# A change to a kernel

A Trainium2 kernel in raw Bass. Each change is traced through the code before it is run; then its result is given, and at the end why.

## The inputs

From the reference program:

~~~python
D_MODEL = 1024
BATCH = 1
SEQ = 512
DEPTH = 1
ROPE_THETA = 500000.0
EPS = 1e-6
Q_BLOCK = 128
NEG = -1e30
MLA_HEADS = 8
MLA_NOPE = 64
MLA_ROPE = 32
MLA_QK = MLA_NOPE + MLA_ROPE
MLA_V = 64
MLA_Q_LORA = 768
MLA_KV_LORA = 256
NSA_HEADS = 8
NSA_KV_GROUPS = 2
NSA_REP = NSA_HEADS // NSA_KV_GROUPS
NSA_HEAD = 64
NSA_ROT = NSA_HEAD // 4
CMP_LEN = 32
CMP_STRIDE = 16
CMP_HIDDEN = 256
SEL_LEN = 64
SEL_TOP = 8
SEL_Q_BLOCK = 64
WINDOW = 256
N_NSA_BRANCH = 3
FORCE_BONUS = 1e4
KV_W = NSA_KV_GROUPS * NSA_HEAD
N_BRANCH = 2
D_FF = -(-8 * D_MODEL // (3 * 256)) * 256
N_MOD = 6
IN_SIZES = (MLA_Q_LORA, MLA_KV_LORA, MLA_ROPE, NSA_HEADS * NSA_HEAD,
            KV_W, KV_W, KV_W, KV_W, KV_W, KV_W,
            NSA_HEADS * N_NSA_BRANCH, D_MODEL, D_MODEL)
D_IN = sum(IN_SIZES)
DEPTH_2 = 2
HEAD_DIM = 64
N_HEADS = D_MODEL // HEAD_DIM
N_HEADS_A = N_HEADS // 4
N_HEADS_B = N_HEADS // 4
N_HEADS_C = N_HEADS - N_HEADS_A - N_HEADS_B
WIDTH_A = N_HEADS_A * HEAD_DIM
def setup_inputs(seed=0):
    out = dict(first_inputs(seed))
    for name, value in second_inputs(seed + 1).items():
        if name != "x":
            out[name + "_2"] = value
    return out
def setup_inputs(seed=0):
    import zlib
    import numpy as np
    out = dict(_drawn_inputs(seed))
    spreads = {}
    factors = {'norm1_gain': 8.0,
     'mla_q_a_gain': 8.0,
     'mla_kv_a_gain': 8.0,
     'mla_q_gain': 8.0,
     'mla_k_gain': 8.0,
     'nsa_q_gain': 8.0,
     'nsa_kc_gain': 8.0,
     'nsa_ks_gain': 8.0,
     'nsa_kw_gain': 8.0,
     'cmp_pos_k': 8.0,
     'cmp_w1_k': 3.048,
     'cmp_w2_k': 3.172,
     'cmp_pos_v': 4.097,
     'norm2_gain': 7.092,
     'g_mix_2': 2.992,
     'lambda_k1_2': 4.108,
     'lambda_q2_2': 2.84,
     'g_diff_2': 42.848,
     'g_ffn_2': 7.945,
     'conv_b_2': 15.498,
     'g_final_2': 22.924}
    for name, (base, spread) in spreads.items():
        noise = np.random.default_rng([zlib.crc32(name.encode()), seed]).standard_normal(out[name].shape)
        drawn = base * np.exp(spread * noise) if base else spread * noise
        out[name] = __import__('jax').numpy.asarray(drawn.astype(out[name].dtype))
    for name, factor in factors.items():
        out[name] = (out[name] * factor).astype(out[name].dtype)
    return out
~~~

## The kernel

This version passes the check below. Parts that the changes do not touch are left out, as marked.

~~~python
import math
from contextlib import ExitStack
import numpy as np
import concourse.bass as bass
from concourse import mybir
D_MODEL, SEQ = 1024, 512
P = 128
KD = D_MODEL // P
TT = SEQ // P
LAYERS = 2
MLA_HEADS, MLA_NOPE, MLA_ROPE, MLA_V = 8, 64, 32, 64
MLA_QK = MLA_NOPE + MLA_ROPE
# ... lines 13 to 39 left out
OPERAND = {"M1": "A11", "M5": "S1", "M4": "A22", "M6": "S2", "M2": "A12", "M3": "S4", "M7": "S3"}
RING = 8
class Products:
    def __init__(self, n_slabs):
        self.order = []
        for n in range(n_slabs + 1):
# ... lines 46 to 49 left out
            if n < n_slabs - 1:
                self.order += [("M6", n), ("M2", n), ("M3", n), ("M7", n)]
            if n == n_slabs - 1:
                self.order += [("M6", n), ("M3", n), ("M7", n), ("M2", n)]
# ... lines 54 to 56 left out
        self.before, held = [], {}
# ... lines 58 to 60 left out
        self.after = {before: j for j, before in enumerate(self.before) if before is not None}
# ... lines 62 to 73 left out
SEVEN = ("M1", "M5", "M6", "M2", "M3", "M7", "M4")
class PairCounts:
# ... lines 76 to 94 left out
    def low(self, n, what):
# ... lines 96 to 98 left out
        return self.pool_lows + 4 * n + {"M1": 1, "M6": 2, "M2": 3, "M7": 4}[what]
# ... lines 100 to 106 left out
IN_ORDER = ("M1", "M2", "M4", "M5", "M6", "M3", "M7")
FORM = {"M4": 3, "M5": 2, "M6": 0, "M7": 1}
class InputCounts:
    def __init__(self, layer):
        self.layer = layer
# ... lines 112 to 124 left out
    def low(self, n, what):
        if what in ("M1", "M2", "M4", "M7"):
            return self.pool_lows + 4 * n + ("M1", "M2", "M4", "M7").index(what) + 1
# ... lines 128 to 134 left out
for _name, _n in (("norm1", KD), ("norm2", KD), ("q_a", Q_LORA // P), ("kv_a", KV_LORA // P),
                  ("mix", LAYERS * KD), ("ffn", LAYERS * KD), ("final", KD), ("ada_b", N_ADA),
# ... lines 137 to 156 left out
def build(nc, xT_d, slabs_d, ada_d, c_d, cols_d, rows_d, consts_d, strips_d, pos_d, cpos_d,
# ... lines 158 to 162 left out
    with ctx:
# ... lines 164 to 181 left out
        small = sb("small", [P, 64])
# ... lines 183 to 256 left out
        t3 = at("t3", 49152, [P, KD + 1, SEQ])
        f_hi = at("f_hi", 0, [P, KD, SEQ], f32r)
        f_lo = at("f_lo", 16384, [P, KD, SEQ], f32r)
# ... lines 260 to 287 left out
        ys_hi = [at(f"ys_hi{i}", 81920 + 8192 * i, [P, 4, 256], f32r) for i in range(4)]
        ys_lo = [at(f"ys_lo{i}", 86016 + 8192 * i, [P, 4, 256], f32r) for i in range(4)]
# ... lines 290 to 299 left out
        PS = ctx.enter_context(nc.psum_tensor("PS", [P, 8, 512], f32))
# ... lines 301 to 312 left out
        def col(name, i=0, n=1):
            a = COLS[name][0]
            return cols[:, a + i:a + i + n]
# ... lines 316 to 320 left out
        halves, quarters = small[:, 32:34], small[:, 34:38]
        q_gain, q_cols, group_mask = small[:, 40:41], small[:, 42:44], small[:, 44:46]
        eps_c = small[:, 0:1]
        norm1_b = small[:, 48:56]
        lam_c = small[:, 2:3]
# ... lines 326 to 338 left out
        x_ready, sq_ready, mean_ready, root_ready = sem("x_ready"), sem("sq_ready"), sem("mean_ready"), sem("root_ready")
# ... lines 340 to 386 left out
        in_formed, xt_sum, xt_pool, xt_hi = sem("in_formed"), sem("xt_sum"), sem("xt_pool"), sem("xt_hi")
# ... lines 388 to 449 left out
        def _(sp):
# ... lines 451 to 519 left out
            for k in range(0, KD, 2):
                sp.wait_ge(part_ready, first + k + 2)
                sp.dma_start(out_d[:, k:k + 2, :], t3[:, k:k + 2, :]).then_inc(stored, 16)
            sp.wait_ge(stored, 16 * KD // 2)
        @block.gpsimd
        def _(pool):
# ... lines 526 to 551 left out
            def layer_low(layer, ct):
                b11, b12, b21, b22 = (t3[:, k:k + 4, q:q + 256] for k in (0, 4) for q in (0, 256))
                x1, x2, x3, x4 = x_sums
# ... lines 555 to 566 left out
                nc.gpsimd.tensor_tensor(x3[:], b22, b12, ALU.subtract).then_inc(part_ready, 1)
# ... lines 568 to 570 left out
                for n in range(PAIRS):
                    if n == 0:
                        for what in ("M1", "M6", "M2"):
                            low(n, what).then_inc(op_pool_low, 1)
                    pool.wait_ge(hi_done, ct.whole_hi + 2 * n + 1)
                    nc.gpsimd.tensor_tensor(w_lo[:, v, 0:1024], raw[:, v, 0:1024], w_hi[:, v, 0:1024].bitcast(f32),
                                            ALU.subtract)
                    low(n, "M7").then_inc(op_pool_low, 1)
                    pool.wait_ge(w_summed, ct.sums + 4 * n + 4)
                    low(n, "M4").then_inc(slab_split, 1)
                    pool.wait_ge(op_dve_low, ct.low(n, "V"))
                    pool.drain().then_inc(slab_split, 1)
                    if n + 1 < PAIRS:
                        for what in ("M1", "M6", "M2"):
                            low(n + 1, what).then_inc(op_pool_low, 1)
                for a, b in ((0, 512), (512, 1024), (1024, 1536), (1536, 2048)):
                    pool.wait_ge(op_hi, ct.highs + 7 * PAIRS + (1 if b < 2048 else 2))
                    last = nc.gpsimd.tensor_tensor(w_lo[:, g, a:b], raw[:, g, a:b], w_hi[:, g, a:b].bitcast(f32),
                                                   ALU.subtract)
                last.then_inc(slab_split, 1)
                own.skipped += 1
                whole_low(ct.up + N_UP + 1, PIECE)
                return ct.up + N_UP + 2
            def input_low(ct):
                def low(n, what):
                    pool.wait_ge(op_hi, ct.high(n, what))
                    return nc.gpsimd.tensor_tensor(in_ring(w_lo, ct, n, what), in_operand(ct, what),
                                                   in_ring(w_hi, ct, n, what).bitcast(f32), ALU.subtract)
                x3 = in_sums[FORM["M7"]]
                pool.wait_ge(in_formed, KD * (ct.layer + 1))
                nc.gpsimd.tensor_tensor(x3[:], in_form[:, 4:8, 256:512], in_form[:, 0:4, 256:512], ALU.subtract
                                        ).then_inc(xt_pool, 1)
                def release(n):
                    pool.wait_ge(w_summed, ct.sums + 4 * n + 4)
                    pool.drain().then_inc(slab_split, 1)
                for n in range(IN_HALVED):
                    low(n, "M1").then_inc(op_pool_low, 1)
# ... lines 608 to 621 stand in the diff
                    for half in (0, 1):
                        c = slice(1024 * half, 1024 * half + 1024)
                        pool.wait_ge(op_hi, ct.highs + 7 * IN_HALVED + 2 * s + half + 1)
                        last = nc.gpsimd.tensor_tensor(w_lo[:, slot, c], raw[:, slot, c], w_hi[:, slot, c].bitcast(f32),
                                                       ALU.subtract)
                    last.then_inc(slab_split, 1)
                own.skipped += 2 * IN_HALVED + 2
                return ct.base + N_IN2
            def halved_low():
                for j, (what, n) in enumerate(PRODUCTS.order):
                    name = OPERAND[what]
                    if name in ("S1", "S4"):
                        continue
                    if name == "A22":
                        pool.wait_ge(w_summed, 4 * n + 4)
                    pool.wait_ge(op_hi, j + 1)
                    nc.gpsimd.tensor_tensor(ring_slot(w_lo, j), operand(j), ring_slot(w_hi, j).bitcast(f32), ALU.subtract
                                            ).then_inc(slab_split if name == "A22" else op_pool_low, 1)
                own.skipped += HALVED + 1
            def split_first(n):
                pool.wait_ge(slab_loaded[n], 16)
                cuts = [slice(a, a + PIECE) for a in range(0, SLAB, PIECE)]
                def low(j):
                    pool.wait_ge(piece_hi, 4 * n + j + 1)
                    nc.gpsimd.tensor_tensor(w_lo[:, n, cuts[j]], raw[:, n, cuts[j]], w_hi[:, n, cuts[j]].bitcast(f32),
                                            ALU.subtract).then_inc(piece_split, 1)
                for j in range(4):
                    nc.gpsimd.tensor_tensor(w_hi[:, n, cuts[j]], raw[:, n, cuts[j]], zero[:, 0:PIECE], ALU.add
                                            ).then_inc(piece_hi, 1)
                    if j > 0:
                        low(j - 1)
                pool.drain().then_inc(hi_done, 1)
                low(3)
                pool.drain().then_inc(slab_split, 1)
            def heads_by(x, inv):
                for t in range(TT):
                    nc.gpsimd.tensor_tensor(x[:, t], x[:, t], inv[:, MLA_HEADS * t:MLA_HEADS * t + MLA_HEADS].unsqueeze(2)
# ... lines 659 to 675 left out
            def mla_heads():
# ... lines 677 to 692 left out
                inv = stats[:, 176:208].rearrange("p (t h) -> p t h", t=TT).unsqueeze(3)
                for t in (0, 2):
                    nc.gpsimd.tensor_tensor(kv_x[:, t:t + 2, :, MLA_NOPE:MLA_QK],
                                            k_pe[:, t:t + 2].to_broadcast([P, 2, MLA_HEADS, MLA_ROPE]),
                                            inv[:, t:t + 2].to_broadcast([P, 2, MLA_HEADS, MLA_ROPE]), ALU.mult)
# ... lines 698 to 748 left out
        class Place:
            def __init__(self):
                self.meets = self.slab = self.drain = self.norms = self.bank = 0
                self.tile = self.value = self.map = self.pair = self.acopies = self.dcopies = 0
                self.turn = self.turn_a = self.turn_d = self.part = self.ffn = self.conv = 0
# ... lines 754 to 834 left out
        def key_range(job, j):
            lo = max(0, j - 2) if job["window"] else 0
            return lo, j - lo + 1
# ... lines 838 to 913 left out
        def turn_split(src, hi, lo, n, gains=None):
            return [(lambda tt, i=i: src(tt, i), hi[:, i, :], lo[:, i, :], gains[i] if gains else None)
                    for i in range(n)]
        c_splits = turn_split(lambda tt, i: z[:, 2, tt, 128 * i:128 * i + 128] if i < 4
                              else z[:, 3, tt, 128 * (i - 4):128 * (i - 4) + 128], c_hi, c_lo, 8,
                              [col("q_a", i) for i in range(6)] + [col("kv_a", i) for i in range(2)])
# ... lines 920 to 923 left out
        def _(pe):
# ... lines 925 to 930 left out
            def norm(t, residual=True, warm=16):
                ks = (3, 5, 6, 7) if residual else range(KD)
                for k in ks:
                    if residual and k < 6:
                        pe.wait_ge(pair_ready, at_.pairs + 1)
                        at_.pairs += 1
                    else:
                        pe.wait_ge(sq_ready, KD * at_.norms + k + 1)
                    last = nc.tensor.matmul(PS[:, 0, :], mean_w, t[:, k, :], start=not residual and k == 0,
                                            stop=k == ks[-1])
                last.then_inc(mean_ready, 1)
                at_.norms += 1
                for _ in range(warm):
                    nc.tensor.matmul(PS[:, 7 if residual else 3, 0:256], ident, causal[:, 0:256], start=True, stop=True)
# ... lines 945 to 955 left out
            def slab_tokens(slot, hi, lo, k0, nk, n, banks, halves, start, stop, ready=None,
# ... lines 957 to 959 left out
                for k in range(nk):
                    if ready:
                        ready(k0 + k)
                    for tt in range(TT):
# ... lines 964 to 966 left out
                        for hf in range(halves):
                            last = three(PS[:, (banks + halves * tt + hf) % 8, 0:w], hi[:, k0 + k, ts], lo[:, k0 + k, ts],
# ... lines 969 to 986 left out
            def input_halves(ct, t, inside):
# ... lines 988 to 1000 left out
                def product(n, what):
                    if what in ("M1", "M2", "M4", "M7"):
# ... lines 1003 to 1024 left out
                    if what in ("M6", "M3", "M7"):
                        pe.wait_ge(snapped, ct.snap(n, {"M6": "M1", "M3": "M5", "M7": "M6"}[what]))
                    bank, first = in_bank(n, what), what in ("M1", "M2", "M4", "M5")
                    wh, wl = in_ring(w_hi, ct, n, what), in_ring(w_lo, ct, n, what)
                    for i in (0, 1):
                        out = PS[:, bank, 256 * i:256 * i + 256]
                        for k in range(4):
                            ts = slice(128 * i, 128 * i + 128)
                            if what in FORM:
                                xh, xl = ys_hi[FORM[what]][:, k, ts], ys_lo[FORM[what]][:, k, ts]
                            else:
                                k0, q0 = {"M1": (0, 0), "M2": (4, 0), "M3": (4, 256)}[what]
                                ts = slice(q0 + 128 * i, q0 + 128 * i + 128)
                                xh, xl = f_hi[:, k0 + k, ts], f_lo[:, k0 + k, ts]
# ... lines 1039 to 1042 left out
                    last.then_inc(slab_used if what in ("M4", "M7") else op_used, 1)
                for s in (0, 1):
                    pe.wait_ge(slab_split, base + s + 1)
                    slab_tokens((base + s) % 2, f_hi, f_lo, 4 * s, 4, 512, 0, 1, s == 0, s == 1, ready,
# ... lines 1047 to 1050 left out
                for s in (0, 1):
                    pe.wait_ge(slab_split, base + N_IN2 - 1 + s)
                    slab_tokens((base + s) % 2, f_hi, f_lo, 4 * s, 4, 512, 4, 1, s == 0, s == 1, None,
# ... lines 1054 to 1077 left out
            def project(hi, lo, n, ready, bank_ready=None, after=None, by_bank=1, first=0):
                for s in range(first, n):
                    pe.wait_ge(slab_split, at_.slab + 1)
                    slab_features(at_.slab % 2, 2, 1024, lambda k: hi[:, 2 * s + k, :], lambda k: lo[:, 2 * s + k, :],
# ... lines 1082 to 1106 left out
            def moving_half(what, k):
                if what in ("M1", "M2", "M3"):
                    k0, q0 = {"M1": (0, 0), "M2": (4, 0), "M3": (4, 256)}[what]
                    return (f_hi[:, k0 + k, q0:q0 + 256], f_lo[:, k0 + k, q0:q0 + 256])
                i = {"M5": 0, "M6": 1, "M7": 2, "M4": 3}[what]
                return xs_hi[i][:, k, :], xs_lo[i][:, k, :]
            def up_halves():
                ready = part_waits()
                for half in (0, 1):
                    for u in (0, 1):
                        n = at_.slab + 2 * half + u
                        feature_slab_fill(n % 2, 2 * half + u, n, f_hi, f_lo, ready if half == u == 0 else None,
                                          plain_first)
                for j, (what, n) in enumerate(PRODUCTS.order):
# ... lines 1121 to 1127 left out
                    if n == 0 and what in ("M5", "M6", "M7", "M4"):
                        pe.wait_ge(part_low, at_.part + {"M5": 1, "M6": 3, "M7": 2, "M4": 4}[what])
# ... lines 1130 to 1144 left out
                    if what in ("M6", "M3", "M7"):
                        pe.wait_ge(snapped, 3 * n + {"M6": 1, "M3": 2, "M7": 3}[what])
# ... lines 1147 to 1157 left out
            def feature_slab_fill(slot, quarter, n, hi, lo, ready=None, first_signal=None, bank_ready=None):
                pe.wait_ge(slab_split, n + 1)
                slab_features(slot, 8, 256, lambda k: hi[:, k, :], lambda k: lo[:, k, :],
# ... lines 1161 to 1173 left out
            def early_pair(base, layer):
# ... lines 1175 to 1178 left out
                squares_mean(t3, 4)
                at_.x += KD
                feature_slab_fill((base + 1) % 2, 1, base + 1, u_hi, u_lo, None, up_first)
            def up_pairs(layer):
# ... lines 1183 to 1186 left out
                for u in (0, 1):
                    feature_slab_fill((par + u) % 2, 2 + u, base + 2 + u, f_hi, f_lo, ready if u == 0 else None,
                                      up_first)
                for u in (0, 1):
                    pe.wait_ge(prod_ready, ct.feats + 2)
                    feature_slab_fill((par + u) % 2, u, base + 4 + u, f_hi, f_lo, None, up_first)
                x_at = at_.part
                def product(n, what):
# ... lines 1195 to 1201 left out
                    if n == 0 and what in ("M5", "M6", "M7", "M4"):
                        pe.wait_ge(part_low, x_at + {"M5": 1, "M6": 2, "M7": 3, "M4": 4}[what])
# ... lines 1204 to 1212 left out
                    if what in ("M6", "M3", "M7"):
                        pe.wait_ge(snapped, ct.snaps + 3 * n + {"M6": 1, "M3": 2, "M7": 3}[what])
# ... lines 1215 to 1223 left out
                def value(n, b):
# ... lines 1225 to 1231 left out
                    for k in range(KD):
                        last = three(PS[:, b, :], wh[:, k, bs], wl[:, k, bs], f_hi[:, k, :], f_lo[:, k, :],
# ... lines 1234 to 1295 left out
            def attend(jobs, ring, s_banks=S_BANKS, banks_ready=None, also=None, fill=FILL):
# ... lines 1297 to 1309 left out
                for step in range(plan.steps):
                    if step < n:
                        m, c, j, _ = plan.scores[step]
                        lo, nb = key_range(jobs[m], j)
# ... lines 1314 to 1320 left out
                        nc.tensor.matmul(PS[:, step % s_banks, 0:128 * nb], query_tile(jobs[m]["q"][c], j),
                                         jobs[m]["k"][:, 128 * lo:128 * (lo + nb)], start=True, stop=True
# ... lines 1323 to 1325 left out
                    for v in plan.pvs.get(step - 1, ()):
                        m, j, _ = plan.values[v]
                        lo, nb = key_range(jobs[m], j)
# ... lines 1329 to 1331 left out
                        for b in range(nb):
                            last = nc.tensor.matmul(PS[:, 6 + m % O_BANKS, 64 * j:64 * j + 64],
                                                    turned_slot(ring, v, 512)[:, 128 * b:128 * b + 128],
                                                    jobs[m]["v"](lo + b), start=b == 0, stop=b == nb - 1)
                        last.then_inc(pv_done, 1)
                    for v in plan.turns.get(step, ()):
                        m, j, i = plan.values[v]
                        lo, nb = key_range(jobs[m], j)
# ... lines 1340 to 1358 left out
            norm(t1, residual=False)
# ... lines 1360 to 1549 left out
            project(m_hi, m_lo, N_WOUT, part_waits(),
                    lambda b: pe.wait_ge(bank_free, at_.free + 8 + b + 1), mean_of_first(t3), by_bank=2)
            at_.free += 16
            def mlp(t, mean=False, early=None):
                if early is None:
                    norm(t3)
# ... lines 1556 to 1562 left out
            for layer in range(LAYERS):
# ... lines 1564 to 1606 left out
                        two_transpose(turn_step[step], 3)
                    if step in o2_step:
                        o2_transpose(o2_step[step])
                attend(two_jobs, (ring_2, ring_x, ring_y), s_banks=3, banks_ready=two_operands, also=o2_also, fill=FILL_2)
                at_.turn += KD
                at_.turn_a += KD
                at_.turn_d += KD
                order = [i for _, i, _ in O2_TURNS] + [3]
                def o2_banks(b):
                    if b < 3:
                        pe.wait_ge(scores_masked, at_.tile)
                    elif b == 3:
                        pe.wait_ge(turned_dve, base + KD)
                    elif b < 6:
                        pe.wait_ge(copied_act, at_.acopies)
                        pe.wait_ge(copied_dve, at_.dcopies)
                    else:
                        pe.wait_ge(out_used, m0 + len(two_jobs))
                def last_turn(b):
                    if b == 2:
                        o2_transpose(KD - 1)
                pe.wait_ge(slab_split, at_.slab + 1)
                slab_features(at_.slab % 2, 2, 1024, lambda k: o_hi[:, k, :], lambda k: o_lo[:, k, :],
                              lambda b: b, True, False, ready=lambda k: pe.wait_ge(turned_dve, base + order.index(k) + 1),
                              bank_ready=o2_banks, order=(0, 1, 2, 4, 5, 6, 7, 3), after=last_turn)
                at_.slab += 1
                project(o_hi, o_lo, N_WOUT, lambda k: pe.wait_ge(turned_dve, base + order.index(k) + 1),
                        None, first=1)
                mlp(t4 if layer < LAYERS - 1 else t3, layer == LAYERS - 1, layer)
            norm(t3, warm=0)
            meet()
        @block.scalar
        def _(act):
            at_ = Place()
# ... lines 1641 to 1647 stand in the diff
                    A(PS[:, k, :] if residual and k in (0, 2, 4) else t[:, k, :], xT[:, k, :], ACT.Square
                      ).then_inc(sq_ready, 1)
                if residual:
                    at_.x += KD
# ... lines 1652 to 1658 stand in the diff
                for k in range(KD):
                    act.wait_ge(part_ready, at_.part + k + 1)
                    if shift is None:
                        A(hi[:, k, :], t[:, k, :], ACT.Copy).then_inc(part_hi, 1)
                    else:
                        A(hi[:, k, :], t[:, k, :], ACT.Identity, bias=shift[:, k:k + 1]).then_inc(part_hi, 1)
                at_.part += KD
            def gained(t, hi, gain):
                A(small[:, 8:9], eps_c, ACT.Sqrt)
                for k in range(KD):
                    act.wait_ge(x_ready, at_.x + k + 1)
                    A(PS[:, 5, :] if k == 5 else t[:, k, :], xT[:, k, :], ACT.Square).then_inc(sq_ready, 1)
                    A(hi[:, k, :], xT[:, k, :], ACT.Copy, scale=gain[:, k:k + 1]).then_inc(gain_hi, 1)
                for k in range(KD):
                    A(in_form[:, k, :], xT[:, k, :], ACT.Copy, scale=gain[:, k:k + 1]).then_inc(in_formed, 1)
                at_.x += KD
                at_.norms += 1
                at_.mixes += 1
            def input_halves(ct):
                layer = ct.layer
                def form_high(what, ready, n):
                    act.wait_ge(ready, n)
                    A(ys_hi[FORM[what]][:], in_sums[FORM[what]][:], ACT.Copy).then_inc(xt_hi, 1)
                def high(n, what):
                    name = OPERAND[what]
                    if name[0] == "S":
                        act.wait_ge(w_summed, ct.sums + 4 * n + {"S1": 2, "S2": 2, "S4": 3, "S3": 4}[name])
                    else:
                        m = ct.slab(n, 0 if name == "A11" else 1)
                        act.wait_ge(slab_loaded[m % 2], 16 * (m // 2) + 16)
                    A(in_ring(w_hi, ct, n, what), in_operand(ct, what), ACT.Copy).then_inc(op_hi, 1)
                def last_high(s, half):
                    m, c = ct.base + N_IN2 - 2 + s, slice(1024 * half, 1024 * half + 1024)
                    act.wait_ge(slab_loaded[m % 2], 16 * (m // 2) + 16)
# ... lines 1693 to 1704 left out
                A(tok, tok, ACT.Sqrt, bias=eps_c).then_inc(root_ready, 1)
                form_high("M6", xt_sum, 3 * layer + 3)
                form_high("M7", xt_pool, layer + 1)
# ... lines 1708 to 1714 left out
                for n in range(IN_HALVED):
# ... lines 1716 to 1723 left out
                    high(n, "M7")
# ... lines 1725 to 1754 left out
            def turn_split_high(items, bank0=0):
                for n, (_, hi, lo, gain) in enumerate(items):
                    act.wait_ge(turned, at_.turn + n + 1)
                    A(hi, PS[:, (bank0 + n) % 8, :], ACT.Copy, scale=1.0 if gain is None else gain).then_inc(turned_act, 1)
                at_.turn += len(items)
            def root(v, d):
                A(v, v, ACT.Sqrt, scale=1.0 / d, bias=eps_c[0:v.shape[0]])
            def attend(jobs, ring, also=None, late=None):
# ... lines 1763 to 1765 left out
                for step in range(plan.steps):
                    if step < n:
# ... lines 1768 to 1770 left out
                        if plan.before[step] is not None:
                            act.wait_ge(probsT_ready, v0 + plan.before[step] + 1)
                        A(probs_slot(ring, plan.slots[step], 128 * nb),
                          masked_slot(ring, plan.masks[step], 128 * nb), ACT.Exp,
                          scale=-1.0,
                          bias=negmax[:, step % 8:step % 8 + 1],
# ... lines 1777 to 1799 left out
            norm(t1, None, residual=False)
            def first_mod(k):
                act.wait_ge(mod_summed, k + 1)
                A(mod[:, KD + k:KD + k + 1], mod[:, KD + k:KD + k + 1], ACT.Identity, scale=col("norm1", k),
                  bias=norm1_b[:, k:k + 1])
                A(mod[:, k:k + 1], mod[:, k:k + 1], ACT.Identity, bias=col("ada_b", k)).then_inc(mod_ready, 1)
            for k in (0, 1, 2):
                first_mod(k)
            for k in range(KD):
# ... lines 1809 to 1812 left out
                A(h_hi[:, k, :], PS[:, 5, :], ACT.Identity, bias=mod[:, k:k + 1]).then_inc(part_hi, 1)
# ... lines 1814 to 1841 left out
            A(stats[:, 0:40], stats[:, 0:40], ACT.Sqrt, scale=1.0 / HD, bias=eps_c).then_inc(heads_root, 1)
# ... lines 1843 to 1860 left out
            A(stats[0:N_PAIR, 48:49], stats[0:N_PAIR, 48:49], ACT.Sqrt, scale=1.0 / HD, bias=eps_c[0:N_PAIR]
# ... lines 1862 to 1871 left out
            A(c_p[:, :, 0:N_PAIR], c_sm[:, :, 0:N_PAIR], ACT.Exp, scale=-1.0).then_inc(c_probs, 1)
# ... lines 1873 to 1880 left out
            A(stats[:, 136:140], stats[:, 136:140], ACT.Sqrt, scale=1.0 / KV_LORA, bias=eps_c).then_inc(latents_root, 1)
# ... lines 1882 to 1901 left out
            A(stats[:, 40:48], stats[:, 40:48], ACT.Sqrt, scale=1.0 / HD, bias=eps_c).then_inc(heads_root, 1)
# ... lines 1903 to 1929 left out
            def mla_also(step):
# ... lines 1931 to 1937 left out
                if step == 8:
                    act.wait_ge(mla_sum, 3)
                    A(stats[:, 144:208], stats[:, 144:208], ACT.Sqrt, scale=1.0 / MLA_QK, bias=eps_c
# ... lines 1941 to 1961 left out
            def early_parts(t, gain, third):
                A(small[:, 8:9], eps_c, ACT.Sqrt)
# ... lines 1964 to 1972 left out
                A(t[:, KD, :], PS[:, 4, :], ACT.Sqrt, bias=eps_c).then_inc(root_ready, 1)
                high_parts(t, f_hi)
# ... lines 1975 to 1979 left out
            def mlp_halves():
                shift = mod[:, 3 * KD:4 * KD]
                norm(t3, f_hi, shift)
                for k in range(KD):
                    act.wait_ge(part_low, at_.part - KD + k + 1)
                    A(t3[:, k, :], t3[:, k, :], ACT.Identity, bias=shift[:, k:k + 1]).then_inc(x_shifted, 1)
# ... lines 1986 to 1999 left out
                def high(j):
# ... lines 2001 to 2003 left out
                    if before is None:
# ... lines 2005 to 2067 left out
            def mlp(layer):
                ct = COUNTS[layer]
                g, v = ct.slot, 1 - ct.slot
                early_parts(t3, col("ffn", layer * KD, KD), ct.up + 2)
                def start(f):
# ... lines 2073 to 2088 left out
                    for t, src, fb in ((tg, gate, 0), (tv, val, FB)):
                        w = COLS["conv_w"][0] + (layer * 3 + 2) * 2 * FB + fb + f
                        c = COLS["conv_b"][0] + layer * 2 * FB + fb + f
                        last = A(t, src, ACT.Identity, scale=cols[:, w:w + 1], bias=cols[:, c:c + 1])
# ... lines 2093 to 2139 left out
                for n in range(PAIRS):
# ... lines 2141 to 2151 left out
                    high(n, "M7")
# ... lines 2153 to 2159 left out
                    if final:
                        act.wait_ge(slab_loaded[g], 16 * ((ct.up + N_UP) // 2) + 16)
                        act.wait_ge(op_used, ct.used(n, "M7"))
# ... lines 2163 to 2186 left out
            for layer in range(LAYERS):
                gained(t4, f_hi, col("mix", layer * KD, KD))
                input_halves(INPUTS[layer])
                act.wait_ge(lam_summed, layer + 1)
                A(small[:, 4:6], small[:, 4:6], ACT.Exp).then_inc(lam_ready, 1)
# ... lines 2192 to 2210 left out
                    A(o2_splits[i][1], PS[:, 3, :], ACT.Copy).then_inc(turned_act, 1)
                def o2_also(step):
                    if step == DIFF_SQ:
                        act.wait_ge(out_used, m0 + 8)
                        A(sq_2[:], O2[:, :, 768:1024], ACT.Square).then_inc(diff_sq, 1)
                    if step == DIFF_ROOT:
                        act.wait_ge(diff_sum, layer + 1)
                        A(stats[:, 0:16], stats[:, 0:16], ACT.Sqrt, scale=1.0 / HD, bias=eps_c).then_inc(diff_root, 1)
                def single_turns(step):
                    if step - 1 in turn_step:
                        two_taken(turn_step[step - 1])
                    if step - 1 in o2_step:
                        n = o2_step[step - 1]
                        o2_high(n, O2_TURNS[n][1])
                attend(two_jobs, (ring_2, ring_x, ring_y), also=o2_also, late=single_turns)
                o2_high(KD - 1, 3)
                at_.turn += KD
                at_.slab += N_WOUT
                mlp(layer)
            norm(t3, None)
            meet()
        @block.vector
        def _(dve):
            at_ = Place()
            meet = meeting("dve", dve, at_)
            V = nc.vector
            def then(_ins):
                dve.drain()
            def low_part(k, t, hi, lo, shift=None):
                dve.wait_ge(part_hi, at_.part + k + 1)
                if shift is None:
                    V.tensor_tensor(lo[:, k, :], t[:, k, :], hi[:, k, :].bitcast(f32), ALU.subtract
                                    ).then_inc(part_low, 1)
                else:
# ... lines 2245 to 2257 stand in the diff
                        V.scalar_tensor_tensor(out=t[:, k, :], in0=xT[:, k, :], scalar=scale[:, k:k + 1],
                                               in1=inv, op0=ALU.mult, op1=ALU.mult
                                               ).then_inc(part_ready, 1)
                    if hi is not None and k > 0:
                        low_part(k - 1, t, hi, lo, shift)
                at_.part += KD
            def banks(use):
                for b in range(8):
                    if b < 7:
                        dve.wait_ge(bank_done, at_.bank + b + 1)
                    else:
                        dve.wait_ge(slab_used, at_.slab)
                    use(b)
                at_.bank += 7
            def residual(n, t, factor=None, gained=None, early=None, layer=None):
                at_.slab += n
                low0 = 2 * KD * at_.mixes
                def gained_low(k):
                    dve.wait_ge(gain_hi, low0 + k + 1)
                    V.scalar_tensor_tensor(out=f_lo[:, k, :], in0=xT[:, k, :], scalar=gained[:, k:k + 1],
                                           in1=f_hi[:, k, :].bitcast(f32), op0=ALU.mult, op1=ALU.subtract
                                           ).then_inc(gain_low, 1)
                def early_part(k):
                    dve.wait_ge(gain_hi, KD * (2 * layer + 1) + k + 1)
                    V.scalar_tensor_tensor(out=u_lo[:, k, :], in0=xT[:, k, :], scalar=early[:, k:k + 1],
                                           in1=u_hi[:, k, :].bitcast(f32), op0=ALU.mult, op1=ALU.subtract
                                           ).then_inc(gain_low, 1)
                folded = gained is not None or early is not None
                def fold(k, n, into=PS[:, 5, :]):
                    dve.wait_ge(sq_ready, KD * at_.norms + n)
                    last = V.tensor_tensor(into, PS[:, 5, :], t[:, k, :], ALU.add)
                    if k < 7:
                        dve.drain()
                    return last
                def use(k):
                    if factor is None:
# ... lines 2294 to 2307 left out
                    if gained is not None and k > 0:
                        gained_low(k - 1)
                    if early is not None and k > 0:
# ... lines 2311 to 2314 left out
                if early is not None:
                    early_part(KD - 1)
                if gained is not None:
# ... lines 2318 to 2323 left out
                if gained is not None:
                    b11, b12, b21, b22 = (in_form[:, k:k + 4, q:q + 256] for k in (0, 4) for q in (0, 256))
                    x2, _, x1, x4 = in_sums
                    def form_low(what):
                        V.tensor_tensor(ys_lo[FORM[what]][:], in_sums[FORM[what]][:], ys_hi[FORM[what]][:].bitcast(f32),
# ... lines 2329 to 2339 left out
                    dve.wait_ge(xt_hi, 4 * at_.mixes + 1)
# ... lines 2341 to 2344 left out
                    dve.wait_ge(root_ready, at_.roots)
                    V.reciprocal(tok, tok)
                    dve.drain().then_inc(tok_inv, 1)
                    dve.wait_ge(xt_hi, 4 * at_.mixes - 2)
# ... lines 2349 to 2356 left out
            def turn_split_low(items, bank0=0):
                for n, (_, hi, lo, gain) in enumerate(items):
                    dve.wait_ge(turned_act, at_.turn_a + n + 1)
                    V.scalar_tensor_tensor(out=lo, in0=PS[:, (bank0 + n) % 8, :], scalar=1.0 if gain is None else gain,
                                           in1=hi.bitcast(f32), op0=ALU.mult, op1=ALU.subtract
# ... lines 2362 to 2388 left out
            def scale_heads(x, inv, gain, d0=0):
                shape = list(x.shape)
                then(V.tensor_tensor(x, x, inv.rearrange("p (t h) -> p t h", t=shape[1]).unsqueeze(3)
# ... lines 2392 to 2395 left out
            def attend(jobs, ring, s_banks=S_BANKS, also=None, late=None):
# ... lines 2397 to 2399 left out
                for step in range(plan.steps):
                    if step < n:
# ... lines 2402 to 2404 left out
                        if plan.masked_before[step] is not None:
# ... lines 2406 to 2436 left out
            def join(ring, plan, jobs, tiles):
# ... lines 2438 to 2442 left out
                then(V.reciprocal(r, two))
# ... lines 2444 to 2450 left out
            def finish(jb, m, of):
                inv = stats[:, 216 + 4 * (m % 2):220 + 4 * (m % 2)]
                then(V.reciprocal(inv, rowsum[:, of, :]))
                if jb["coef"] is not None:
                    then(V.tensor_tensor(inv, inv, jb["coef"], ALU.mult))
                o = PS[:, 6 + m % O_BANKS, 0:TT * HD].rearrange("p (t d) -> p t d", t=TT)
                by = inv.unsqueeze(2).to_broadcast([P, TT, HD])
# ... lines 2458 to 2460 left out
                else:
                    for tt in range(TT):
                        V.scalar_tensor_tensor(out=jb["out"][:, tt, :], in0=o[:, tt, :], scalar=inv[:, tt:tt + 1],
                                               in1=jb["out"][:, tt, :], op0=ALU.mult, op1=ALU.add)
                    dve.drain().then_inc(out_used, 1)
            V.memset(small[:, 0:32], EPS)
# ... lines 2467 to 2498 left out
            then(V.scalar_tensor_tensor(out=norm1_b, in0=col("ada_b", KD, KD), scalar=1.0, in1=col("norm1", 0, KD),
# ... lines 2500 to 2503 left out
            dve.wait_ge(root_ready, 1)
            then(V.reciprocal(PS[:, 4, :], PS[:, 1, :]))
# ... lines 2506 to 2576 left out
            then(V.reciprocal(stats[:, 0:40], stats[:, 0:40]))
# ... lines 2578 to 2584 left out
            then(V.reciprocal(stats[0:N_PAIR, 48:49], stats[0:N_PAIR, 48:49]))
# ... lines 2586 to 2619 left out
            then(V.reciprocal(sums, sums))
# ... lines 2621 to 2626 left out
            then(V.reciprocal(stats[:, 128:140], stats[:, 128:140]))
# ... lines 2628 to 2640 left out
            then(V.reciprocal(stats[:, 40:48], stats[:, 40:48]))
# ... lines 2642 to 2662 left out
            def mla_also(step):
# ... lines 2664 to 2677 left out
                if step == 10:
                    dve.wait_ge(mla_root, 1)
                    V.reciprocal(stats[:, 144:208], stats[:, 144:208]).then_inc(mla_inv, 1)
# ... lines 2681 to 2687 left out
            scaled(t2, g_hi, g_lo, inv_rms[:], sc1, sh1)
# ... lines 2689 to 2693 left out
            then(V.tensor_tensor(mod[:, 2 * KD:5 * KD], mod[:, 2 * KD:5 * KD], col("ada_b", 2 * KD, 3 * KD), ALU.add))
            then(V.scalar_tensor_tensor(out=sc2, in0=sc2, scalar=1.0, in1=col("norm2", 0, KD), op0=ALU.add,
# ... lines 2696 to 2720 left out
            residual(N_WOUT, t3, gt1)
            def mlp_halves():
                norm(t3, f_hi, f_lo, sc2, sh2)
                dve.wait_ge(x_shifted, KD)
                b11, b12, b21, b22 = (t3[:, k:k + 4, q:q + 256] for k in (0, 4) for q in (0, 256))
                x1, x2, x3, x4 = x_sums
                V.tensor_tensor(x1[:], b12, b11, ALU.subtract).then_inc(part_ready, 1)
                then(V.tensor_tensor(x3[:], b22, b12, ALU.subtract).then_inc(part_ready, 1))
# ... lines 2729 to 2743 left out
                def sums(n):
# ... lines 2745 to 2754 left out
                    if n > 0:
                        dve.wait_ge(op_pool_low, PRODUCTS.pool_low[PRODUCTS.at["M7", n - 1]])
# ... lines 2757 to 2764 left out
                def take_22(n):
                    used("M7", n)
# ... lines 2767 to 2787 left out
                plain(0)
                plain(1)
                sums(0)
                low("M5", 0)
                plain(2)
                plain(3)
                low("M3", 0)
                for n in range(HALVED):
                    if n > 0:
                        take_22(n - 1)
                    if n + 1 < HALVED:
                        sums(n + 1)
                        low("M5", n + 1)
                    if n > 0 and n % 2 == 0:
                        multiply(n // 2 - 1)
                    if n + 1 < HALVED:
                        take_11(n)
                        low("M3", n + 1)
                        take_12(n)
                b_low(0)
                b_low(1)
                take_12(HALVED - 1)
                take_22(HALVED - 1)
                dve.wait_ge(op_hi, len(PRODUCTS.order) + 1)
                V.tensor_tensor(w_lo[:, 0, 1024:2048], raw[:, 0, 1024:2048], w_hi[:, 0, 1024:2048].bitcast(f32),
                                ALU.subtract).then_inc(op_dve_low, 1)
                take_11(HALVED - 1)
                for f in range(2, 8):
                    b_low(f)
                multiply(HALVED // 2 - 1)
                for f in range(8, FB):
                    b_low(f)
                at_.slab += N_UP
                modulate_more(3 * KD, 5, ada_last, aux[:, 0, :])
                then(V.tensor_tensor(gt2, gt2, col("ada_b", 5 * KD, KD), ALU.add))
                residual(N_DOWN, t4, gt2, col("mix", 0, KD))
            def mlp(layer):
                norm(t3, f_hi, f_lo, col("ffn", layer * KD, KD))
                ct = COUNTS[layer]
                v = 1 - ct.slot
                def taps(f):
                    gate, val, _ = gate_of(f)
                    dve.wait_ge(conv_started, ct.feats + f + 1)
                    for tap in (1, 0):
                        for t, src, fb in ((tg, gate, 0), (tv, val, FB)):
                            w = COLS["conv_w"][0] + (layer * 3 + tap) * 2 * FB + fb + f
                            sh = 2 - tap
                            V.scalar_tensor_tensor(out=t[:, sh:], in0=src[:, 0:SEQ - sh], scalar=cols[:, w:w + 1],
                                                   in1=t[:, sh:], op0=ALU.mult, op1=ALU.add)
                        last = dve.drain()
                    last.then_inc(conv_ready, 1)
                def product(f):
                    dve.wait_ge(silu_ready, ct.feats + f + 1)
                    V.tensor_tensor(a_all[:, f, :], gate_of(f)[2], tv, ALU.mult).then_inc(prod_ready, 1)
                def sums(n):
                    w = pair_blocks(ct)
                    a11, a12, a21, a22 = (w[:, k:k + 4, f:f + 128] for f in (0, 128) for k in (0, 4))
                    s1, s2, s3, s4 = (pair_sum(i, n) for i in (1, 2, 3, 4))
                    dve.wait_ge(slab_loaded[ct.slot], 16 * (ct.gate_slab(n) // 2) + 16)
                    dve.drain()
                    then(V.tensor_tensor(s1, a21, a22, ALU.add).then_inc(w_summed, 1))
                    if n > 0:
                        dve.wait_ge(op_pool_low, ct.low(n - 1, "M6"))
                    then(V.tensor_tensor(s2, s1, a11, ALU.subtract).then_inc(w_summed, 1))
                    V.tensor_tensor(s4, a12, s2, ALU.subtract).then_inc(w_summed, 1)
                    if n > 0:
                        dve.wait_ge(op_pool_low, ct.low(n - 1, "M7"))
                    V.tensor_tensor(s3, a11, a21, ALU.subtract).then_inc(w_summed, 1)
                def low(n, what):
                    dve.wait_ge(op_hi, ct.high(n, what))
                    V.tensor_tensor(pair_ring(w_lo, ct, n, what), pair_operand(ct, n, what),
                                    pair_ring(w_hi, ct, n, what).bitcast(f32), ALU.subtract).then_inc(op_dve_low, 1)
                def take(n, what, bank, half, q, signal):
                    dve.wait_ge(op_used, ct.used(n, what))
                    if what == "M3":
# ... lines 2863 to 2869 left out
                for b in (0, 1):
# ... lines 2871 to 2874 left out
                    for bank in (b, 2 + b):
                        V.tensor_tensor(PS[:, bank, :], PS[:, bank, :], t3[:, KD, :], ALU.mult)
# ... lines 2877 to 2893 left out
                for n in range(PAIRS):
# ... lines 2895 to 2904 left out
                    take(n, "M7", 4, 1, 256, c22_taken)
# ... lines 2906 to 2920 left out
                residual(N_DOWN, t4 if following < LAYERS else t3, None,
                         col("mix", following * KD, KD) if following < LAYERS else None)
            mlp_halves()
            for layer in range(LAYERS):
# ... lines 2925 to 2928 left out
                def rope(chunk):
# ... lines 2930 to 2936 left out
                    if chunk == 3:
                        for i, (a, b) in enumerate((("lq1", "lk1"), ("lq2", "lk2"))):
                            then(V.tensor_tensor_reduce(out=lam_junk[:], in0=row(a, layer * DIFF, DIFF),
                                                        in1=row(b, layer * DIFF, DIFF), scale=1.0, scalar=0.0,
                                                        op0=ALU.mult, op1=ALU.add, accum_out=small[:, 4 + i:5 + i]))
# ... lines 2942 to 2949 left out
                def last_sums(n):
# ... lines 2951 to 2954 left out
                    if n > 0:
                        dve.wait_ge(op_pool_low, ct.low(n - 1, "M7"))
# ... lines 2957 to 2972 left out
                dve.wait_ge(xt_hi, 4 * layer + 3)
                V.tensor_tensor(ys_lo[FORM["M6"]][:], in_sums[FORM["M6"]][:], ys_hi[FORM["M6"]][:].bitcast(f32),
# ... lines 2975 to 2977 left out
                for n in range(IN_HALVED):
# ... lines 2979 to 2995 left out
                    take(n, "M7", 1, 1).then_inc(c22_taken, 1)
                    take(n, "M7", 1, 0).then_inc(c21_taken, 1)
# ... lines 2998 to 3013 left out
                then(V.tensor_tensor(lam_c, small[:, 5:6], small[:, 4:5], ALU.subtract))
# ... lines 3015 to 3025 left out
                def o2_also(step):
# ... lines 3027 to 3030 left out
                    if step == DIFF_SCALE:
                        dve.wait_ge(diff_root, layer + 1)
                        then(V.reciprocal(stats[:, 0:16], stats[:, 0:16]))
# ... lines 3034 to 3047 left out
                residual(N_WOUT, t3, early=col("ffn", layer * KD, KD), layer=layer)
                mlp(layer)
            norm(t3, None, None, col("final", 0, KD))
# ... lines 3051 to 3065 left out
def host_arrays(a):
# ... lines 3067 to 3090 left out
    for layer in range(LAYERS):
# ... lines 3092 to 3095 left out
    col_src = {"norm1": a["norm1_gain"], "norm2": a["norm2_gain"], "q_a": a["mla_q_a_gain"],
               "kv_a": a["mla_kv_a_gain"], "mix": a["g_mix_2"], "ffn": a["g_ffn_2"], "final": a["g_final_2"],
# ... lines 3098 to 3136 left out
~~~

## The check

Each version is built for the chip and then run in the instruction-level simulator with its race detector on. The run must end, and the outputs must be finite and agree with the reference within bounds. A version can fail by a data race, a semaphore race, a deadlock, NaN or inf, wrong values, a read of memory that it has not written, or a refusal by the build. The simulator fills memory that was never written with NaN and refuses most reads of bytes that still belong to an earlier tile.

## Change 1, to the kernel above

~~~diff
--- before.py
+++ after.py
@@ -608,14 +608,14 @@
                     if n > 0:
                         release(n)
                     low(n, "M2").then_inc(op_pool_low, 1)
+                    if n == 0:
+                        pool.wait_ge(xt_hi, 4 * ct.layer + 4)
+                        nc.gpsimd.tensor_tensor(ys_lo[FORM["M7"]][:], x3[:], ys_hi[FORM["M7"]][:].bitcast(f32),
+                                                ALU.subtract)
                     low(n, "M4").then_inc(op_pool_low, 1)
                     if n == 0:
                         release(n)
                     release(n)
-                    if n == 0:
-                        pool.wait_ge(xt_hi, 4 * ct.layer + 4)
-                        nc.gpsimd.tensor_tensor(ys_lo[FORM["M7"]][:], x3[:], ys_hi[FORM["M7"]][:].bitcast(f32),
-                                                ALU.subtract)
                     low(n, "M7").then_inc(op_pool_low, 1)
                 for s in (0, 1):
                     slot = (ct.slot + s) % 2
@@ -1641,7 +1641,7 @@
             meet = meeting("act", act, at_)
             A = nc.scalar.activation
             def norm(t, hi, shift=None, residual=True):
-                A(small[:, 8:9], eps_c, ACT.Sqrt)
+                A(small[:, 8:9], eps_c, ACT.Ln if residual else ACT.Sqrt)
                 for k in range(KD):
                     if residual:
                         act.wait_ge(x_ready, at_.x + k + 1)
@@ -1652,7 +1652,12 @@
                 at_.norms += 1
                 act.wait_ge(mean_ready, at_.norms)
                 at_.roots += 1
-                A(t[:, KD, :] if residual else PS[:, 1, :], PS[:, 0, :], ACT.Sqrt, bias=eps_c).then_inc(root_ready, 1)
+                if residual:
+                    A(t[:, KD, :], PS[:, 0, :], ACT.Ln, bias=eps_c)
+                    act.drain()
+                    A(t[:, KD, :], t[:, KD, :], ACT.Exp, scale=-0.5).then_inc(root_ready, 1)
+                else:
+                    A(PS[:, 1, :], PS[:, 0, :], ACT.Sqrt, bias=eps_c).then_inc(root_ready, 1)
                 if hi is not None:
                     high_parts(t, hi, shift)
             def high_parts(t, hi, shift=None):
@@ -2245,13 +2250,11 @@
                     V.scalar_tensor_tensor(out=lo[:, k, :], in0=t[:, k, :], scalar=shift[:, k:k + 1],
                                            in1=hi[:, k, :].bitcast(f32), op0=ALU.add, op1=ALU.subtract
                                            ).then_inc(part_low, 1)
-            def norm(t, hi, lo, scale, shift=None, kept=None):
+            def norm(t, hi, lo, scale, shift=None):
                 at_.norms += 1
                 at_.roots += 1
                 dve.wait_ge(root_ready, at_.roots)
-                inv = t[:, KD, :] if kept is None else kept[:]
-                then(V.reciprocal(inv, t[:, KD, :]))
-                scaled(t, hi, lo, inv, scale, shift)
+                scaled(t, hi, lo, t[:, KD, :], scale, shift)
             def scaled(t, hi, lo, inv, scale, shift=None):
                 for k in range(KD + 1):
                     if k < KD:
~~~

### Trace

1. The diff, hunk by hunk.
 - Hunk 1 (Pool, `input_low`): the `n == 0` subtraction into `ys_lo[FORM["M7"]]`, with its wait `xt_hi >= 4 * ct.layer + 4`, moves from after both releases to before `low(0, "M4")`. It touches `ys_lo[1]`, `ys_hi[1]`, `x3`, and delays one `op_pool_low` and two `slab_split` increments.
 - Hunk 2 (Scalar, `norm`): the warming activation into `small[:, 8:9]` becomes `ACT.Ln` for `residual=True`.
 - Hunk 3 (Scalar, `norm`): for `residual=True`, `Sqrt` into `t[:, KD, :]` becomes `Ln`, a drain, then `Exp` with `scale=-0.5`, with `root_ready` incremented on the last. For `residual=False`, `Sqrt` into `PS[:, 1, :]` stays.
 - Hunk 4 (Vector, `norm`): the reciprocal of `t[:, KD, :]`, its drain and the `kept` parameter go; `scaled` now takes `t[:, KD, :]` as `inv`.

2. Hunk 1, data. `x3` is `in_sums[FORM["M7"]]` = `in_sums[1]`, written by Pool itself and signalled by `xt_pool`. Scalar copies it into `ys_hi[1]` in `form_high("M7", xt_pool, layer + 1)`, which increments `xt_hi`. The wait for `4 * layer + 4` is 4 for layer 0 and 8 for layer 1, that is, four forms per layer. Scalar issues `form_high("M6", ...)` and then `form_high("M7", ...)`; Vector's M6 wait is `4 * layer + 3`, which agrees with M7 being the fourth. The operands are the same as before the move, and Pool's own write of `x3` is behind Scalar's `xt_pool` wait and Pool's `xt_hi` wait. Both inputs are SBUF, legal for Pool.

3. Hunk 1, progress. Can Pool now wait on something that needs `low(0, "M4")`? Scalar reaches `form_high("M7")` after `A(tok, tok, ACT.Sqrt, bias=eps_c)` and after `xt_sum >= 3 * layer + 3`. Among the printed links are Pool to `xt_hi`, Scalar to `xt_sum` and `xt_pool`, and Vector to `xt_hi` and `root_ready`; none of these names `op_pool_low` for M4. The producer of the token mean in PE's `input_halves` and lines 1693 to 1704 are left out, so a ring through PE cannot be shown or excluded. No printed cycle follows from the move.

4. Hunk 1, consumer. PE reads `ys_lo[1]` for product M7. Pool writes it before `low(0, "M4")`, and `low(0, "M7")` comes later on the same queue. The subtraction itself carries no increment. The two releases between them execute `pool.drain()` before M7's increment. The Trainium skill's PSUM page says that a drain waits for the engine to go fully idle, so by then the subtraction is complete. That preserves the cover that M7's `op_pool_low` needs.

5. Hunks 2 and 3. For input v = mean + eps, `Ln` gives ln v, and `Exp` with scale −0.5 gives v^(−0.5), the reciprocal root wanted. `mean_w` feeds PS bank 0 and v is positive because eps is added. Is the read of `t[:, KD, :]` by `Exp` ordered after the `Ln` write on the same engine? `act.drain()` stands between them, and the increment hangs on the `Exp`. Both functions have entries on the Scalar engine; the skill's page on activation LUTs names a set containing both exp and ln. The `small[:, 8:9]` warm write is scratch, as before. The `residual=False` form still gives a plain root into `PS[:, 1, :]`, and Vector still does `then(V.reciprocal(PS[:, 4, :], PS[:, 1, :]))` after `root_ready >= 1`. That path is consistent.

6. Hunk 4, order. `dve.wait_ge(root_ready, at_.roots)` remains, and `scaled` reads the row that Scalar wrote before that increment. Dropping the Vector drain loses no write that needed it, since the reciprocal was the only one there. The printed Vector calls of `norm` have no `kept` argument: `norm(t3, f_hi, f_lo, sc2, sh2)`, `norm(t3, f_hi, f_lo, col("ffn", ...))` and `norm(t3, None, None, col("final", 0, KD))`.

7. Which Scalar instruction writes the row for each of these three Vector calls?
 - `mlp_halves`: Scalar runs `norm(t3, f_hi, shift)`, with `residual` defaulting to true. The row holds v^(−0.5). Correct.
 - The final norm: Scalar runs `norm(t3, None)`. The row holds v^(−0.5). Correct.
 - `mlp(layer)`, layers 0 and 1: Scalar does not call `norm`. It runs `early_parts(t3, col("ffn", layer * KD, KD), ct.up + 2)`, whose line is `A(t[:, KD, :], PS[:, 4, :], ACT.Sqrt, bias=eps_c).then_inc(root_ready, 1)`. The diff does not alter it. The row holds v^(+0.5).

8. Does Vector invert that row anywhere else in `mlp(layer)`? Its first statement is `norm(t3, f_hi, f_lo, col("ffn", layer * KD, KD))`. Inside it, after the wait, `scaled` executes `scalar_tensor_tensor(out=t[:, k, :], in0=xT[:, k, :], scalar=scale[:, k:k + 1], in1=inv, op0=ALU.mult, op1=ALU.mult)`. For k = 0, a middle k = 4 and k = 7 this yields x · gain · sqrt(mean + eps), where x · gain / sqrt(mean + eps) is meant. The deleted `V.reciprocal(inv, t[:, KD, :])` was the inversion for this path, and no statement runs between the wait and `scaled`.

9. How far does it spread? `high_parts(t, f_hi)` splits the scaled `t3` into `f_hi`, with `f_lo` formed by Vector, and the up projections use these. The early products were formed from unnormalised `u_hi`, `u_lo`, and Vector multiplies banks `b` and `2 + b` by `t3[:, KD, :]`, which again applies the root instead of its inverse. Each normalised token is therefore off by the factor mean + eps. It would vanish only for a mean square of about 1 in every token. The residual stream here is unnormalised between blocks, and nothing in the code pins it to 1; the inputs even enlarge gains by factors such as 8.0 and 7.945.

10. Is it NaN instead? The row is a finite positive root, and the following steps printed are products, a convolution by `Identity` and a gated multiply. The printed code gives no division by zero or root of a negative value from this error. The later norm takes Ln of a positive mean plus eps. Finite but wrong values are the natural result. The semaphore counts are unchanged, because each Scalar path still gives one `root_ready`.

11. Weighing. The fault in steps 7 and 8 is certain on every schedule: in both layers' `mlp`, a square root is used as its reciprocal. The moved Pool wait in step 3 leaves only an unproved possibility of a cycle through omitted lines. The Ln and Exp pair itself is ordered by the drain and numerically sound. The forecast is that the run ends, and the outputs are finite but disagree with the reference.

Verdict before the run: it gives wrong values (chance of passing: 4 in 100).

### Result

The version produced NaN or inf.

~~~text
NonfiniteError: dt.float32@xT_set:[[4096, 128], [1, 512]]_acted has 65536 nonfinite elements, 100%
~~~

## Trying a fix

Steps 7 and 8 found it: `early_parts` leaves roots uninverted. Likely overflow, contrary to step 10: the message's `xT` slice, 128 rows of stride 4096 by 512 columns, is all 65536 elements; its activated result, likely a `Square`, is nonfinite.

~~~diff
--- before.py
+++ after.py
@@ -1966,5 +1966,5 @@
             at_.slab += N_GATE + N_OM + N_ON + N_WOUT
             def early_parts(t, gain, third):
-                A(small[:, 8:9], eps_c, ACT.Sqrt)
+                A(small[:, 8:9], eps_c, ACT.Ln)
                 for k in range(KD):
                     act.wait_ge(x_ready, at_.x + k + 1)
@@ -1976,5 +1976,7 @@
                 act.wait_ge(mean_ready, at_.norms)
                 at_.roots += 1
-                A(t[:, KD, :], PS[:, 4, :], ACT.Sqrt, bias=eps_c).then_inc(root_ready, 1)
+                A(t[:, KD, :], PS[:, 4, :], ACT.Ln, bias=eps_c)
+                act.drain()
+                A(t[:, KD, :], t[:, KD, :], ACT.Exp, scale=-0.5).then_inc(root_ready, 1)
                 high_parts(t, f_hi)
             def whole_high(n):
~~~

Both layers' `early_parts` now leave the reciprocal root that `scaled` and the multiplication of banks `b` and `2 + b` need. `root_ready` still rises once, after the `Exp`, and the drain orders its read behind the `Ln` write. No space is added. What remains is the moved Pool wait, whose chain runs through left-out lines, and the accuracy of `Ln` and `Exp`; neither looks likely to fail. Chance of passing: 87 in 100.

The patched version passed the check.

The run confirms the cause: with only `early_parts` changed, the check passes; it was not run on a chip. The patch cures the fault and keeps the change whole, with one more activation and one more drain written in each call of `early_parts`. That `Square` was the instruction reported remains likely, not shown. The moved Pool subtraction ran only together with the other hunks, so it has no proof of its own.

## Why change 1 failed

The rule comes from the code: when a shared helper stops inverting, each path into it has to supply the inverse, from the producer of its input row or from a step between the two. In the kernel before the change, the unconditional `V.reciprocal(inv, t[:, KD, :])` served every call of Vector's `norm`, and by writing in place it served the later multiply of the banks too.

The wrong factor can also overflow. For residual size r, the block input is about r² instead of about 1. `product(f)` multiplies a gate by a value, so large values grow roughly as r⁴, and `residual` adds the result to `xT`. The second layer raises that again, to order r¹⁶, and a square doubles the exponent. Infinity likely follows, and a split that subtracts an infinity from itself gives NaN. Which instruction overflowed first is not printed.

A chip would apply the same wrong factor, since the arithmetic itself is wrong (not run).

The trace in hindsight. Steps 7 and 8 reached the cause. Step 10 went wrong: "Finite but wrong values are the natural result." It looked for division by zero and roots of negatives, and assumed without checking that products stay in fp32 range.

Step 9 already had the factor mean + eps, and step 10 did not follow it through `product(f)` and the second layer. The sizes of the weights are not printed, so the growth is an estimate, but it should have outweighed a plain finite mismatch.

Step 11 repeated that conclusion. Step 3's possible cycle from the moved Pool wait did not appear: the patched version keeps that move and passed. Steps 2, 4, 5 and 6 stand.

To carry over. When a shared normalisation helper stops inverting, check every producer of its input row, and every other reader of that row if the helper inverted it in place. If one still hands over a root that nothing else inverts, follow the excess factor through gated products and repeated layers before calling the result finite.
